# Two-layer forward pass: differential attention, then an RWKV-style recurrent layer

A Trainium2 kernel in Tile, and a series of changes to it. Each change is traced through the code, then its result is given.

`layer0` projects norm-weighted tokens head by head with split F32R matmuls (`mm3`), applies rotary tables and two-map softmax attention on TensorE, ScalarE and VectorE, and writes the residual stream to `g.xd` in DRAM. `layer1` walks 16 channel pairs: `stage1` builds decay and Gram tiles, `t_solve` and `t_combine` invert the per-chunk triangular systems, `scan_pair` carries the state over 8 chunks, and `group_norm` and `gate` finish a pair. Different pairs are in flight at once, with all but the last two pairs' gated rows passing through `g.yd2` until the output projection. Tags with one to sixteen slots hold the SBUF tiles, and matmul results go to tagged PSUM tiles. Tracked dependencies on tiles, SBUF and DRAM alike, order the engines, while `high_priority` and `issue_after` only shape the schedule.

## The kernel

This version passes the check below.

~~~python
import math
from contextlib import ExitStack
import numpy as np
import concourse.bacc as _bacc
import concourse.bass as bass
import concourse.tile as tile
from concourse import mybir
from concourse._compat import with_exitstack
from concourse.bass_utils import run_bass_kernel_spmd
from concourse.masks import make_identity
F32 = mybir.dt.float32
F32R = mybir.dt.float32r
I32 = mybir.dt.int32
AF = mybir.ActivationFunctionType
ALU = mybir.AluOpType
AX = mybir.AxisListType
PSUM = bass.MemoryType.PSUM
DRAM = bass.MemoryType.DRAM
P = 128
D = 2048
T = 512
KT = D // P
NT = T // P
NH = 8
EPS = 1e-6
LAMBDA_INIT = 0.8 - 0.6 * math.exp(0.0)
NEG = -3.0e38
class Ctx:
    pass
AHEAD = 1000000
def ahead(offset):
    def deco(f):
        def g_(g, *a, **k):
            with g.tc.high_priority(offset=offset):
                return f(g, *a, **k)
        return g_
    return deco
urgent = ahead(AHEAD)
def rsqrt(g, out, v, n, tag):
    nc = g.nc
    sh = g.small.tile([P, n], I32, name="rs_i", tag=tag + "i")
    t = g.small.tile([P, n], F32, name="rs_t", tag=tag + "t")
    nc.vector.tensor_single_scalar(sh[:], v.bitcast(I32), 1, ALU.logical_shift_right)
    nc.vector.tensor_scalar(sh[:], sh[:], -1.0, float(0x5F3759DF), ALU.mult, ALU.add)
    y = sh[:].bitcast(F32)
    for i in range(3):
        nc.vector.tensor_mul(t[:], y, y)
        nc.vector.scalar_tensor_tensor(t[:], t[:], -0.5, v, ALU.mult, ALU.mult)
        o = out if i == 2 else y
        nc.vector.scalar_tensor_tensor(o, t[:], 1.5, y, ALU.add, ALU.mult)
@urgent
def split_w(g, parts, kg, cols, k0):
    nc = g.nc
    raw = g.wraw.tile([P, kg, cols], F32, name="wraw", tag="wraw")
    at = 0
    for w, c0, n in parts:
        with g.tc.issue_after(g.last) if g.last else ExitStack():
            ld = nc.sync.dma_start(
                out=raw[:, :, at : at + n],
                in_=w[k0 * P : (k0 + kg) * P, c0 : c0 + n].rearrange("(k p) c -> p k c", p=P),
            )
        at += n
    g.last = g.last and ld.ins
    hi = g.wh.tile([P, kg, cols], F32R, name="wh", tag="wh")
    lo = g.wl.tile([P, kg, cols], F32R, name="wl", tag="wl")
    nc.scalar.copy(hi[:], raw[:])
    nc.vector.tensor_sub(lo[:], raw[:], hi[:].bitcast(F32))
    return hi, lo
def qk_cols(aps, h):
    win = aps["da_w_in"][0]
    return [(win, h * 256, 256), (win, D + h * 256, 256)]
def mm3(nc, out, aH, aL, bH, bL, start, stop):
    nc.tensor.matmul(out, aH, bH, start=start, stop=False)
    nc.tensor.matmul(out, aH, bL, start=False, stop=False)
    nc.tensor.matmul(out, aL, bH, start=False, stop=stop)
def unit_tok(g, aH, aL, parts, cols, npp=NT, more=None):
    nc = g.nc
    pts = [g.pp.tile([P, 512], F32, name="pp", tag="pp") if t < npp else
           g.ps.tile([P, 512], F32, name="pt", tag="pb", bufs=2) for t in range(NT)]
    KG = 1024 // cols
    for k0 in range(0, KT, KG):
        wh, wl = g.first.pop(0) if g.first else split_w(g, parts, KG, cols, k0)
        if more:
            more(k0 + 2 * KG)
        for t in range(NT):
            for k in range(KG):
                kk = k0 + k
                s = slice(t * P, (t + 1) * P)
                mm3(nc, pts[t][:, :cols], aH[kk][:, s], aL[kk][:, s], wh[:, k, :], wl[:, k, :],
                    kk == 0, kk == KT - 1)
    return pts
def load_rows(g, pieces, rows):
    nc = g.nc
    t = g.tmpc.tile([P, P], F32, name="prow", tag="junk", bufs=2)
    for r0, n, ap in pieces:
        nc.sync.dma_start(out=t[r0 : r0 + n, :], in_=ap)
    ps = g.ps.tile([P, 512], F32, name="prp", tag="pb")
    nc.tensor.transpose(ps[:, :rows], t[:rows, :], g.ident[:rows, :rows])
    o = g.const.tile([P, rows], F32, name=f"prm{pieces[0][2].tensor.name}")
    nc.vector.tensor_copy(o[:], ps[:, :rows])
    return o
def rope_tables(g, aps):
    nc = g.nc
    c, tmp = g.lc, g.tmpc
    pos_i = tmp.tile([P, NT], I32, name="pos_i")
    nc.sync.dma_start(out=pos_i[:], in_=aps["positions"].rearrange("o (t p) -> (o p) t", p=P),)
    pos = tmp.tile([P, NT], F32, name="pos")
    nc.vector.tensor_copy(pos[:], pos_i[:])
    inv = tmp.tile([P, 64], F32, name="inv")
    nc.sync.dma_start(out=inv[:], in_=aps["inv_freq"].partition_broadcast(P))
    ang = tmp.tile([P, NT, 64], F32, name="ang")
    for t in range(NT):
        nc.vector.tensor_scalar(ang[:, t, :], inv[:], pos[:, t : t + 1], None, ALU.mult)
    n = tmp.tile([P, NT, 64], F32, name="nturn")
    MAGIC = 12582912.0
    nc.vector.tensor_scalar(n[:], ang[:], 1.0 / (2 * math.pi), MAGIC, ALU.mult, ALU.add)
    nc.vector.tensor_scalar(n[:], n[:], MAGIC, None, ALU.subtract)
    rest = 2 * math.pi
    for bits in (4, 12, 20, None):
        part = rest if bits is None else math.floor(rest * 2 ** (bits - 2)) / 2 ** (bits - 2)
        rest -= part
        nc.vector.scalar_tensor_tensor(ang[:], n[:], -part, ang[:], ALU.mult, ALU.add)
    nc.vector.tensor_scalar(ang[:], ang[:], math.pi, -math.pi, ALU.min, ALU.max)
    sn = tmp.tile([P, NT, 64], F32, name="sn")
    cs = tmp.tile([P, NT, 64], F32, name="cs")
    nc.scalar.activation(sn[:], ang[:], AF.Sin)
    nc.scalar.activation(cs[:], ang[:], AF.Sin, scale=0.5)
    nc.vector.tensor_mul(cs[:], cs[:], cs[:])
    nc.vector.tensor_scalar(cs[:], cs[:], -2.0, 1.0, ALU.mult, ALU.add)
    g.C = c.tile([P, NT, 2, P], F32, name="ropeC")
    g.S = c.tile([P, NT, 2, P], F32, name="ropeS")
    for i, nm in enumerate(("da_q_gain", "da_k_gain")):
        gn = tmp.tile([P, P], F32, name="gain" + nm)
        nc.sync.dma_start(out=gn[:], in_=aps[nm][0].partition_broadcast(P))
        for t in range(NT):
            nc.vector.tensor_mul(g.C[:, t, i, 0:64], cs[:, t, :], gn[:, 0:64])
            nc.vector.tensor_mul(g.C[:, t, i, 64:128], cs[:, t, :], gn[:, 64:128])
            nc.vector.scalar_tensor_tensor(g.S[:, t, i, 0:64], sn[:, t, :], -1.0, gn[:, 64:128],
                                           ALU.mult, ALU.mult)
            nc.vector.tensor_mul(g.S[:, t, i, 64:128], sn[:, t, :], gn[:, 0:64])
def lambda_full(g, aps):
    nc = g.nc
    e = []
    for i in (1, 2):
        a = g.tmpc.tile([P, P], F32, name=f"lq{i}")
        b = g.tmpc.tile([P, P], F32, name=f"lk{i}")
        nc.sync.dma_start(out=a[:], in_=aps[f"da_lam_q{i}"][0].partition_broadcast(P))
        nc.sync.dma_start(out=b[:], in_=aps[f"da_lam_k{i}"][0].partition_broadcast(P))
        nc.vector.tensor_mul(a[:], a[:], b[:])
        s = g.tmpc.tile([P, 1], F32, name=f"ls{i}")
        nc.vector.reduce_sum(s[:], a[:], AX.X)
        nc.scalar.activation(s[:], s[:], AF.Exp)
        e.append(s)
    g.neglam = g.const.tile([P, 1], F32, name="neglam")
    nc.vector.tensor_sub(g.neglam[:], e[1][:], e[0][:])
    nc.vector.tensor_scalar(g.neglam[:], g.neglam[:], LAMBDA_INIT, None, ALU.subtract)
def head_qk(g, h, qk):
    nc, w = g.nc, g.work
    qkT = w.tile([P, 4, T], F32, name="qkT", tag="qkT", bufs=2)
    sq = g.small.tile([P, NT, 2], F32, name="sq", tag="sq")
    for t in range(NT):
        ps = qk[t][:].rearrange("p (a b c) -> p a b c", a=2, b=2)
        ss = g.small.tile([P, 4], F32, name="ss", tag="ss")
        junk = w.tile([P, P], F32, name="junk", tag="junk", bufs=2)
        for c in range(4):
            nc.scalar.activation(junk[:], qk[t][:, c * P : (c + 1) * P], AF.Square,
                                 scale=g.rstd0[:, t : t + 1], accum_out=ss[:, c : c + 1])
        t1 = w.tile([P, 512], F32, name="t1", tag="t1", bufs=2)
        t2 = w.tile([P, 512], F32, name="t2", tag="t2", bufs=2)
        t1v = t1[:].rearrange("p (a b c) -> p a b c", a=2, b=2)
        t2v = t2[:].rearrange("p (a b c) -> p a b c", a=2, b=2)
        def tab(x, lo, hi):
            return x[:, t, :, None, lo:hi].to_broadcast([P, 2, 2, hi - lo])
        nc.vector.tensor_mul(t1v, ps, tab(g.C, 0, P))
        nc.vector.tensor_mul(t2v[:, :, :, 0:64], ps[:, :, :, 64:128], tab(g.S, 0, 64))
        nc.vector.tensor_mul(t2v[:, :, :, 64:128], ps[:, :, :, 0:64], tab(g.S, 64, 128))
        nc.vector.tensor_add(t1[:], t1[:], t2[:])
        nc.vector.tensor_scalar(ss[:], ss[:], 1.0 / P, EPS, ALU.mult, ALU.add)
        rr = g.small.tile([P, 4], F32, name="rr", tag="rr")
        rsqrt(g, rr[:], ss[:], 4, "r4")
        nc.vector.tensor_scalar(rr[:], rr[:], g.rstd0[:, t : t + 1], None, ALU.mult)
        nc.vector.tensor_scalar(sq[:, t, :], rr[:, 0:2], P ** -0.5, None, ALU.mult)
        for c in (2, 3):
            nc.scalar.activation(t1[:, c * P : (c + 1) * P], t1[:, c * P : (c + 1) * P], AF.Copy,
                                 scale=rr[:, c : c + 1])
        pt = g.ps.tile([P, 512], F32, name="pt", tag="pb")
        for c in range(4):
            nc.tensor.transpose(pt[:, c * P : (c + 1) * P], t1[:, c * P : (c + 1) * P], g.ident[:])
        nc.scalar.copy(qkT[:, :, t * P : (t + 1) * P], pt[:].rearrange("p (c q) -> p c q", c=4))
    return qkT, sq
def head_vg(g, h, vg):
    nc, w = g.nc, g.work
    V = w.tile([P, NT, 256], F32, name="V", tag="V", bufs=2)
    G = w.tile([P, NT, 256], F32, name="G", tag="G", bufs=2)
    for t in range(NT):
        nc.scalar.activation(V[:, t, :], vg[t][:, 0:256], AF.Copy, scale=g.rstd0[:, t : t + 1])
        th = w.tile([P, 256], F32, name="th", tag="th", bufs=2)
        nc.scalar.activation(th[:], vg[t][:, 256:512], AF.Tanh, scale=g.hrstd0[:, t : t + 1])
        gs = w.tile([P, 256], F32, name="gs", tag="gs", bufs=2)
        nc.vector.scalar_tensor_tensor(gs[:], vg[t][:, 256:512], g.rstd0[:, t : t + 1], g.subw[:],
                                       ALU.mult, ALU.mult)
        nc.vector.scalar_tensor_tensor(G[:, t, :], th[:], 1.0, gs[:], ALU.add, ALU.mult)
    return V, G
def head_attention(g, h, qkT, sq, V, G):
    nc, w = g.nc, g.work
    yT = w.tile([P, 2, T], F32, name="yTh", tag="yTh", bufs=2)
    for t in range(NT):
        N = (t + 1) * P
        mx = g.small.tile([P, 2], F32, name="mx", tag="mx")
        nb = g.small.tile([P, 2], F32, name="nb", tag="nb")
        sm = g.small.tile([P, 2], F32, name="sm", tag="sm")
        pr = []
        for c in range(2):
            s = g.ps.tile([P, 512], F32, name="sc", tag="pa", bufs=2)
            nc.tensor.matmul(s[:, :N], qkT[:, c, t * P : (t + 1) * P], qkT[:, 2 + c, 0:N],
                             start=True, stop=True)
            nc.vector.tensor_tensor_reduce(
                out=s[:, :N], in0=s[:, :N], in1=g.mask[:, (NT - 1 - t) * P :], scale=1.0, scalar=NEG,
                op0=ALU.add, op1=ALU.max, accum_out=mx[:, c : c + 1])
            nc.vector.scalar_tensor_tensor(nb[:, c : c + 1], mx[:, c : c + 1], -1.0, sq[:, t, c : c + 1],
                                           ALU.mult, ALU.mult)
            p_ = w.tile([P, 512], F32, name=f"p{c}", tag=f"p{c}", bufs=2)
            nc.scalar.activation(p_[:, :N], s[:, :N], AF.Exp, bias=nb[:, c : c + 1],
                                 scale=sq[:, t, c : c + 1], accum_out=sm[:, c : c + 1])
            pr.append(p_)
        r = g.small.tile([P, 2], F32, name="r", tag="r")
        nc.vector.reciprocal(r[:], sm[:])
        rho = g.small.tile([P, 1], F32, name="rho", tag="rho")
        nc.vector.scalar_tensor_tensor(rho[:], sm[:, 0:1], r[:, 1:2], g.neglam[:], ALU.mult, ALU.mult)
        a = w.tile([P, 512], F32, name="a", tag="a", bufs=2)
        nc.vector.scalar_tensor_tensor(a[:, :N], pr[1][:, :N], rho[:], pr[0][:, :N], ALU.mult, ALU.add)
        pt = g.ps.tile([P, 512], F32, name="pt", tag="pb")
        for b in range(t + 1):
            nc.tensor.transpose(pt[:, b * P : (b + 1) * P], a[:, b * P : (b + 1) * P], g.ident[:])
        at = w.tile([P, 512], F32, name="at", tag="at", bufs=2)
        nc.vector.tensor_copy(at[:, :N], pt[:, :N])
        o = g.ps.tile([P, 512], F32, name="o", tag="pc")
        for b in range(t + 1):
            m = nc.tensor.matmul(o[:, :256], at[:, b * P : (b + 1) * P], V[:, b, :], start=b == 0, stop=b == t)
        with g.tc.issue_after(m.ins):
            g.pending()
        junk = w.tile([P, 256], F32, name="junko", tag="junko", bufs=2)
        so = g.small.tile([P, 1], F32, name="so", tag="so")
        nc.scalar.activation(junk[:], o[:, :256], AF.Square, scale=r[:, 0:1], accum_out=so[:])
        nc.vector.tensor_scalar(so[:], so[:], 1.0 / 256, EPS, ALU.mult, ALU.add)
        ro = g.small.tile([P, 1], F32, name="ro", tag="ro")
        rsqrt(g, ro[:], so[:], 1, "r1")
        nc.vector.tensor_mul(ro[:], ro[:], r[:, 0:1])
        y = w.tile([P, 256], F32, name="y", tag="y", bufs=2)
        nc.vector.scalar_tensor_tensor(y[:], o[:, :256], ro[:], G[:, t, :], ALU.mult, ALU.mult)
        def finish(t=t, y=y):
            pt = g.ps.tile([P, 512], F32, name="pt", tag="pb")
            for b in range(2):
                nc.tensor.transpose(pt[:, b * P : (b + 1) * P], y[:, b * P : (b + 1) * P], g.ident[:])
            nc.scalar.copy(yT[:, :, t * P : (t + 1) * P], pt[:, :256].rearrange("p (c q) -> p c q", c=2))
            if t == NT - 1:
                nc.scalar.dma_start(
                    out=g.yd[h * 256 : (h + 1) * 256, :].rearrange("(c p) t -> p c t", p=P), in_=yT[:])
        g.pending = finish
def split_row(g, yr):
    nc = g.nc
    hh = g.hp.tile([P, T], F32R, name="hH", tag="hH")
    hl = g.hp.tile([P, T], F32R, name="hL", tag="hL")
    nc.scalar.copy(hh[:], yr[:])
    nc.vector.tensor_sub(hl[:], yr[:], hh[:].bitcast(F32))
    return hh, hl
def split_rows(g, src, tags, n=KT):
    out = []
    for k in range(n):
        yr = g.work.tile([P, T], F32, name="yr", tag=tags[k % 2], bufs=2)
        g.nc.sync.dma_start(out=yr[:], in_=src[k * P : (k + 1) * P, :])
        out.append(split_row(g, yr))
    return out
def layer0(g, aps):
    nc, tc = g.nc, g.tc
    lx = ExitStack()
    g.lc = lx.enter_context(tc.tile_pool(name="lc0", bufs=1))
    with ExitStack() as cx:
        tmpc = cx.enter_context(tc.tile_pool(name="tmpc", bufs=1))
        xp = cx.enter_context(tc.tile_pool(name="xp", bufs=1))
        g.tmpc = tmpc
        xs = []
        ss = g.const.tile([P, NT], F32, name="ss0")
        for cb in range(4):
            for t in range(NT):
                xt = xp.tile([P, 512], F32, name=f"x{t}_{cb}")
                with tc.high_priority(offset=AHEAD), tc.issue_after(g.last) if g.last else ExitStack():
                    g.last = nc.sync.dma_start(
                        out=xt[:], in_=aps["x"][0, t * P : (t + 1) * P, cb * 512 : (cb + 1) * 512]).ins
                xs.append(xt)
            if cb == 0:
                with tc.high_priority(offset=AHEAD):
                    g.prm_a = load_rows(g, [(0, 32, aps["norm_w"].rearrange("l (k p) -> (l k) p", p=P))], 32)
            if cb < 2:
                g.first.append(split_w(g, qk_cols(aps, 0), 2, 512, 2 * cb))
        g.last = None
        g.hH, g.hL = [], []
        def more(n):
            for k in range(len(g.hH), min(n, KT)):
                ps = g.ps.tile([P, 512], F32, name="xT", tag="pa", bufs=2)
                cb, c0 = k // 4, k % 4 * P
                for t in range(NT):
                    nc.tensor.transpose(ps[:, t * P : (t + 1) * P], xs[cb * NT + t][:, c0 : c0 + P], g.ident[:])
                make_h(g, ps, k)
        qk0 = unit_tok(g, g.hH, g.hL, qk_cols(aps, 0), 512, more=more)
        sc = g.tmpc.tile([P, NT, 4], F32, name="ssc")
        for t in range(NT):
            for cb in range(4):
                junk = xp.tile([P, 512], F32, name="junkx", tag="junkx")
                nc.scalar.activation(junk[:], xs[cb * NT + t][:], AF.Square, accum_out=sc[:, t, cb : cb + 1])
        nc.vector.reduce_sum(ss[:], sc[:], AX.X)
        nc.vector.tensor_scalar(ss[:], ss[:], 1.0 / D, EPS, ALU.mult, ALU.add)
        g.rstd0 = g.const.tile([P, NT], F32, name="rstd0")
        g.hrstd0 = g.const.tile([P, NT], F32, name="hrstd0")
        rsqrt(g, g.rstd0[:], ss[:], NT, "r4")
        nc.vector.tensor_scalar(g.hrstd0[:], g.rstd0[:], 0.5, None, ALU.mult)
        rope_tables(g, aps)
        lambda_full(g, aps)
        g.subw = g.lc.tile([P, 256], F32, name="subw")
        nc.sync.dma_start(out=g.subw[:], in_=aps["da_subln_w"][0].partition_broadcast(P))
        nc.vector.tensor_scalar(g.subw[:], g.subw[:], 0.5 * (1.0 - LAMBDA_INIT), None, ALU.mult)
        g.mask = g.lc.tile([P, T], F32, name="mask")
        nc.gpsimd.memset(g.mask[:], 0.0)
        nc.gpsimd.affine_select(out=g.mask[:], in_=g.mask[:], compare_op=ALU.is_ge, fill=NEG,
                                base=(NT - 1) * P, pattern=[[-1, T]], channel_multiplier=1)
    with ExitStack() as cx:
        g.work = cx.enter_context(tc.tile_pool(name="work", bufs=2))
        win = aps["da_w_in"][0]
        for h in range(NH):
            qk = unit_tok(g, g.hH, g.hL, qk_cols(aps, h), 512) if h else qk0
            qk = head_qk(g, h, qk)
            if h:
                head_attention(g, h - 1, *heads)
            vg = unit_tok(g, g.hH, g.hL, [(win, 2 * D + h * 256, 256), (win, 3 * D + h * 256, 256)], 512)
            heads = qk + head_vg(g, h, vg)
            if h == 1:
                g.tmpc = g.work
                rwkv_consts(g, aps)
        head_attention(g, h, *heads)
        g.pending()
        yH, yL = zip(*split_rows(g, g.yd, ("t1", "t2")))
        g.ssx = g.const.tile([P, NT, 4], F32, name="ssx")
        g.hH, g.hL = [], []
        for cb in range(4):
            cs = slice(cb * 512, (cb + 1) * 512)
            pts = unit_tok(g, yH, yL, [(aps["da_w_out"][0], cb * 512, 512)], 512)
            if cb < 2:
                xq = g.work.tile([P, NT, 512], F32, name="xq", tag="qkT", bufs=2)
                xs = [xq[:, t, :] for t in range(NT)]
            else:
                tags = ("t1", "t2") if cb == 2 else ("p0", "p1")
                xs = [g.work.tile([P, 512], F32, name="xr", tag=tags[t % 2], bufs=2)[:] for t in range(NT)]
            for t in range(NT):
                xr = xs[t]
                nc.sync.dma_start(out=xr, in_=aps["x"][0, t * P : (t + 1) * P, cs])
                nc.vector.tensor_add(xr, xr, pts[t][:])
                nc.scalar.dma_start(out=g.xd[t * P : (t + 1) * P, cs], in_=xr)
                junk = g.work.tile([P, 512], F32, name="junkx", tag="a", bufs=2)
                nc.scalar.activation(junk[:], xr, AF.Square, accum_out=g.ssx[:, t, cb : cb + 1])
            for k in range(4):
                ps = g.ps.tile([P, 512], F32, name="pt", tag="pb")
                for t in range(NT):
                    nc.tensor.transpose(ps[:, t * P : (t + 1) * P], xs[t][:, k * P : (k + 1) * P], g.ident[:])
                make_h(g, ps, KT + cb * 4 + k)
    lx.close()
def make_h(g, ps, col):
    nc = g.nc
    hh = g.hp.tile([P, T], F32R, name="hH", tag="hH")
    hl = g.hp.tile([P, T], F32R, name="hL", tag="hL")
    w = g.prm_a[:, col : col + 1]
    nc.scalar.activation(hh[:], ps[:], AF.Copy, scale=w)
    nc.vector.scalar_tensor_tensor(hl[:], ps[:], w, hh[:].bitcast(F32), ALU.mult, ALU.subtract)
    g.hH.append(hh)
    g.hL.append(hl)
def split_act(g, src, pool, tag):
    nc = g.nc
    hh = pool.tile(list(src.shape), F32R, name="sH" + tag, tag=tag + "H", bufs=1)
    hl = pool.tile(list(src.shape), F32R, name="sL" + tag, tag=tag + "L", bufs=1)
    nc.scalar.copy(hh[:], src)
    nc.vector.tensor_sub(hl[:], src, hh[:].bitcast(F32))
    return hh, hl
def unit_chan(g, parts, cols, step=P):
    nc = g.nc
    n = cols // step
    pts = [g.pp.tile([P, 512], F32, name="pp", tag="pp") for _ in range(n)]
    KG = 8 if cols == P else 4
    for k0 in range(0, KT, KG):
        wh, wl = split_w(g, parts, KG, cols, k0)
        for c in range(n):
            s = slice(c * step, (c + 1) * step)
            for k in range(KG):
                kk = k0 + k
                mm3(nc, pts[c][:step, :], wh[:, k, s], wl[:, k, s], g.hH[kk][:], g.hL[kk][:],
                    kk == 0, kk == KT - 1)
    return pts
@urgent
def shift_mix(g, ps, rows, mu, omu, tag, bufs=2):
    nc, w = g.nc, g.work
    p_ = w.tile([P, T + 1], F32, name="pmix", tag="pmix", bufs=1)
    o_ = w.tile([P, T], F32, name="mix" + tag, tag=tag, bufs=bufs)
    nc.gpsimd.memset(p_[:rows, 0:1], 0.0)
    nc.vector.tensor_mul(p_[:rows, 1:], ps[:rows, :], g.rb[:rows, :])
    nc.scalar.activation(o_[:rows, :], p_[:rows, 1:], AF.Copy, scale=omu)
    nc.vector.scalar_tensor_tensor(o_[:rows, :], p_[:rows, 0:T], mu, o_[:rows, :], ALU.mult, ALU.add)
    return o_
C = 64
NC_ = T // C
HALF = 32
NG = 4
RK = 96
DECAY = math.exp(-0.5)
GN_EPS = 64e-5
def rwkv_consts(g, aps):
    nc, c = g.nc, g.const
    r16 = lambda ap: ap.rearrange("(j p) -> j p", p=P)
    rows = [aps["rw_w0"][0], aps["rw_a0"][0], aps["rw_k_k"][0], aps["rw_k_a"][0],
            aps["rw_r_k"][0].rearrange("h n -> (h n)"), aps["rw_gn_w"][0], aps["rw_gn_b"][0]]
    pb = load_rows(g, [(16 * i, 16, r16(r)) for i, r in enumerate(rows)], 112)
    g.mu = load_rows(g, [(0, 64, r16(aps["rw_mu"][0, 0 : 4 * D]))], 64)
    t = g.tmpc.tile([2, RK], F32, name="mut", tag="junk", bufs=2)
    nc.sync.dma_start(out=t[:], in_=aps["rw_mu"][0, 4 * D :].rearrange("(j p) -> j p", p=RK))
    ps = g.ps.tile([P, 512], F32, name="pt", tag="pb")
    nc.tensor.transpose(ps[:RK, :2], t[:], g.ident[:2, :2])
    g.mut = c.tile([RK, 2], F32, name="mut2")
    nc.vector.tensor_copy(g.mut[:], ps[:RK, :2])
    g.omu = c.tile([P, 64], F32, name="omu")
    g.omut = c.tile([RK, 2], F32, name="omut")
    nc.vector.tensor_scalar(g.omu[:], g.mu[:], -1.0, 1.0, ALU.mult, ALU.add)
    nc.vector.tensor_scalar(g.omut[:], g.mut[:], -1.0, 1.0, ALU.mult, ALU.add)
    g.prm = {}
    for nm, i, a, b in (("hw0", 0, 0.5, 0.0), ("ha0", 1, 0.5, 0.0), ("kk", 2, 1.0, 0.0), ("nkk", 2, -1.0, 0.0),
                        ("hkk", 2, 0.5, 0.0), ("hka", 3, 0.5, 0.0), ("omka", 3, -0.5, 1.0),
                        ("hrk", 4, 0.5, 0.0), ("hgw", 5, 0.5, 0.0), ("hgb", 6, 0.5, 0.0)):
        o = c.tile([P, 16], F32, name="prm_" + nm)
        nc.vector.tensor_scalar(o[:], pb[:, 16 * i : 16 * i + 16], a, b, ALU.mult, ALU.add)
        g.prm[nm] = o
def rwkv_masks(g):
    nc, c = g.nc, g.lc
    g.rmask = c.tile([P, NC_, C], F32, name="rmask")
    nc.gpsimd.memset(g.rmask[:], 1.0)
    nc.gpsimd.memset(g.rmask[:, :, 0:1], 0.0)
    g.gmask = c.tile([P, P], F32, name="gmask")
    nc.gpsimd.memset(g.gmask[:], 1.0)
    for lo in (0, C):
        r = slice(lo, lo + C)
        nc.gpsimd.affine_select(out=g.gmask[r, 0:C], in_=g.gmask[r, 0:C], compare_op=ALU.is_ge, fill=0.0,
                                base=-1, pattern=[[1, C]], channel_multiplier=-1)
        nc.gpsimd.affine_select(out=g.gmask[r, C:P], in_=g.gmask[r, C:P], compare_op=ALU.is_ge, fill=0.0,
                                base=0, pattern=[[1, C]], channel_multiplier=-1)
    g.hdec = c.tile([P, 1], F32, name="hdec")
    nc.gpsimd.memset(g.hdec[:], -0.5 * DECAY)
    g.bones = c.tile([P, P], F32, name="bones")
    nc.gpsimd.memset(g.bones[:], 0.0)
    nc.gpsimd.memset(g.bones[0:C, 0:C], 1.0)
    nc.gpsimd.memset(g.bones[C:P, C:P], 1.0)
    g.ones = c.tile([P, P], F32R, name="ones")
    nc.vector.tensor_copy(g.ones[:], g.bones[:])
class Pair:
    pass
def mus(g, i, j):
    n = i * 16 + j
    return g.mu[:, n : n + 1], g.omu[:, n : n + 1]
def sum_channels(g, out, ones, x):
    h, l = split_act(g, x[:], g.work, "x")
    g.nc.tensor.matmul(out, ones, h[:], start=True, stop=False)
    g.nc.tensor.matmul(out, ones, l[:], start=False, stop=True)
def stage1(g, j, r, k, up):
    nc, w = g.nc, g.work
    p = Pair()
    col = lambda n: g.prm[n][:, j : j + 1]
    ch = lambda ap: ap.rearrange("p (c t) -> p c t", c=NC_)
    th = []
    for i, nm in enumerate(("hw0", "ha0")):
        (uH, uL), (xH, xL) = up, g.dwda[i]
        ps = g.ps.tile([P, 512], F32, name="pt", tag="pb", bufs=2)
        mm3(nc, ps[:], uH[:, i, :], uL[:, i, :], xH[:], xL[:], True, True)
        o = w.tile([P, T], F32, name=f"th{i}", tag=f"th{i}", bufs=1)
        nc.scalar.activation(o[:], ps[:], AF.Tanh, bias=col(nm), scale=0.5)
        th.append(o)
    lw, tha = th
    nc.scalar.activation(lw[:], lw[:], AF.Identity, bias=g.hdec[:], scale=-0.5 * DECAY)
    l = w.tile([P, NC_, C], F32, name="l", tag="l", bufs=1)
    nc.vector.tensor_tensor_scan(l[:].rearrange("p c t -> p (c t)"), g.rmask[:].rearrange("p c t -> p (c t)"),
                                 lw[:], 0.0, ALU.mult, ALU.add)
    m = g.small.tile([P, NC_], F32, name="m", tag="m")
    nc.vector.tensor_scalar(m[:], l[:, :, C - 1], 0.5, None, ALU.mult)
    E = w.tile([P, NC_, C + 1], F32, name="E", tag="E", bufs=1)
    nc.vector.tensor_sub(l[:], l[:], m[:, :, None].to_broadcast([P, NC_, C]))
    nc.scalar.activation(E[:, :, 0], m[:], AF.Exp, scale=-1.0)
    nc.scalar.activation(E[:, :, 1:], l[:], AF.Exp)
    nc.scalar.activation(l[:], l[:], AF.Exp, scale=-1.0)
    p.gam = g.small.tile([P, NC_], F32, name="gam", tag="gam")
    nc.vector.tensor_add(p.gam[:, 0 : NC_ - 1], m[:, 0 : NC_ - 1], m[:, 1:NC_])
    nc.scalar.activation(p.gam[:, 0 : NC_ - 1], p.gam[:, 0 : NC_ - 1], AF.Exp)
    k2 = w.tile([P, T], F32, name="k2", tag="f", bufs=1)
    nc.scalar.activation(k2[:], k[:], AF.Square, scale=col("kk"))
    ps = g.ps.tile([P, 512], F32, name="pt", tag="pb", bufs=2)
    sum_channels(g, ps[:2, :], g.ones[:, 0 : P : C], k2)
    ss = w.tile([2, T], F32, name="ssl", tag="thg", bufs=1)
    nc.scalar.copy(ss[:], ps[:2, :])
    for half in range(2):
        nc.scalar.dma_start(
            out=g.ltd[j % 2, half, :, :, HALF, :],
            in_=ss[:].rearrange("h (c b t) -> h c b t", c=NC_, b=2)[:, :, half, :])
    p.AR = w.tile([P, NC_, 2, C], F32, name="AR", tag="AR", bufs=2)
    BK = w.tile([P, NC_, 2, C], F32, name="BK", tag="BK", bufs=1)
    nc.vector.scalar_tensor_tensor(p.AR[:, :, 0, :], ch(k[:]), col("nkk"), E[:, :, 0:C], ALU.mult, ALU.mult)
    nc.vector.tensor_mul(p.AR[:, :, 1, :], ch(r[:]), E[:, :, 1:])
    f = w.tile([P, T], F32, name="f", tag="f", bufs=1)
    nc.scalar.activation(f[:], tha[:], AF.Identity, bias=col("omka"), scale=col("hka"))
    nc.vector.scalar_tensor_tensor(tha[:], tha[:], 1.0, k[:], ALU.add, ALU.mult)
    nc.vector.tensor_mul(f[:], f[:], k[:])
    for h, r_ in ((0, slice(0, C)), (1, slice(C, P))):
        nc.vector.scalar_tensor_tensor(BK[r_, :, h, :], ch(tha[r_, :]), col("hkk")[r_, :], l[r_, :, :],
                                       ALU.mult, ALU.mult)
        nc.vector.tensor_mul(BK[r_, :, 1 - h, :], ch(f[r_, :]), l[r_, :, :])
    nc.vector.scalar_tensor_tensor(r[:], r[:], col("hrk"), f[:], ALU.mult, ALU.mult)
    p.rf = r
    p.G = w.tile([P, 2, NC_, P], F32, name="G1", tag="G1", bufs=2)
    p.BKT = w.tile([P, NC_, P], F32, name="BKT", tag="BKT", bufs=2)
    for c0 in range(0, NC_, 4):
        gp = [g.ps.tile([P, 512], F32, name="pt", tag="pb", bufs=2), g.ps.tile([P, 512], F32, name="pt", tag="pb", bufs=2)]
        for i in range(4):
            for h, r_ in ((0, slice(0, C)), (1, slice(C, P))):
                nc.tensor.matmul(gp[h][:, i * P : (i + 1) * P], BK[r_, c0 + i, :, :], p.AR[r_, c0 + i, :, :],
                                 start=True, stop=True)
        for h in range(2):
            nc.vector.tensor_mul(p.G[:, h, c0 : c0 + 4, :], gp[h][:].rearrange("p (u t) -> p u t", u=4),
                                 g.gmask[:, None, :].to_broadcast([P, 4, P]))
    for c0 in range(0, NC_, 4):
        ps = g.ps.tile([P, 512], F32, name="pt", tag="pb", bufs=2)
        for i in range(4):
            nc.tensor.transpose(ps[:, i * P : (i + 1) * P], BK[:, c0 + i].rearrange("p s t -> p (s t)"), g.ident[:])
        nc.scalar.copy(p.BKT[:, c0 : c0 + 4], ps[:].rearrange("p (c k) -> p c k", c=4))
    for half in range(2):
        for h in range(2):
            q0 = h * C + half * HALF
            nc.scalar.dma_start(
                out=g.ltd[j % 2, half, h, :, 0:HALF].rearrange("c s t -> s c t"),
                in_=p.G[q0 : q0 + HALF, h, :, half * HALF : (half + 1) * HALF])
    return p
@ahead(AHEAD // 4)
def t_solve(g, j, p):
    nc, w = g.nc, g.work
    NQ = HALF // NG
    LT = w.tile([P, HALF + 1, HALF], F32, name="LT", tag="LT", bufs=1)
    Tm = w.tile([P, NQ, HALF], F32, name="Tm", tag="Tm", bufs=1)
    tmp = w.tile([P, NQ * HALF], F32, name="tmpl", tag="tmpl", bufs=1)
    for i in range(NG):
        nc.sync.dma_start(out=LT[i * 32 : i * 32 + 32], in_=g.ltd[j % 2].rearrange("b h c s t -> (b h c) s t"))
    n2 = LT[:, HALF, :]
    nc.vector.tensor_scalar(n2, n2, 1e-24, None, ALU.max)
    nc.vector.reciprocal(n2, n2)
    nc.gpsimd.memset(Tm[:], 0.0)
    tf = Tm[:].rearrange("p q t -> p (q t)")
    for i in range(NG):
        nc.gpsimd.memset(tf[i * 32 : i * 32 + 32, i :: HALF + NG], 1.0)
    for i in range(HALF - 1):
        n, s = HALF - 1 - i, i // NG + 1
        tt = tmp[:, : n * s].rearrange("p (a b) -> p a b", a=s)
        nc.vector.scalar_tensor_tensor(tt, LT[:, i : i + 1, i + 1 :].to_broadcast([P, s, n]), n2[:, i : i + 1],
                                       Tm[:, 0:s, i : i + 1].to_broadcast([P, s, n]), ALU.mult, ALU.mult)
        nc.vector.tensor_add(Tm[:, 0:s, i + 1 :], Tm[:, 0:s, i + 1 :], tt)
    nc.vector.tensor_mul(Tm[:], Tm[:], n2[:, None, :].to_broadcast([P, NQ, HALF]))
    nc.sync.dma_start(out=g.td[j % 2].rearrange("q l t -> l q t"), in_=Tm[:])
    p.TT = w.tile([P, NC_, C], F32, name="TT", tag="TT", bufs=2)
    for h in range(2):
        for half in range(2):
            o, l0 = half * HALF, half * 16 + h * NC_
            nc.sync.dma_start(
                out=p.TT[h * C + o : h * C + o + HALF, :, o : o + HALF],
                in_=g.td[j % 2].rearrange("q (g l) t -> (q g) l t", g=NG)[:, l0 : l0 + NC_, :])
        nc.gpsimd.memset(p.TT[h * C + HALF : h * C + C, :, 0:HALF], 0.0)
def t_combine(g, j, p):
    nc, w = g.nc, g.work
    T1 = w.tile([P, NC_, HALF], F32, name="T1", tag="T1", bufs=1)
    X = w.tile([P, NC_, HALF], F32, name="X", tag="X", bufs=1)
    px = g.ps.tile([P, 512], F32, name="px", tag="pd", bufs=1)
    N = NC_ * HALF
    nc.vector.transpose(T1[:], p.TT[:, :, 0:HALF])
    for h in range(2):
        b0 = h * C
        lo, hi = slice(b0, b0 + HALF), slice(b0 + HALF, b0 + C)
        for c in range(NC_):
            nc.tensor.matmul(px[hi, c * HALF : (c + 1) * HALF], p.G[lo, h, c, HALF:C], T1[lo, c, :],
                             start=True, stop=True, tile_position=(b0, b0 + HALF))
        nc.scalar.copy(X[hi], px[hi, :N].rearrange("p (c s) -> p c s", c=NC_))
    for h in range(2):
        b0 = h * C
        lo, hi = slice(b0, b0 + HALF), slice(b0 + HALF, b0 + C)
        for c in range(NC_):
            nc.tensor.matmul(px[lo, N + c * HALF : N + (c + 1) * HALF], X[hi, c, :], p.TT[hi, c, HALF:C],
                             start=True, stop=True, tile_position=(b0 + HALF, b0))
        nc.scalar.copy(p.TT[lo, :, HALF:C], px[lo, N:].rearrange("p (c s) -> p c s", c=NC_))
        r_ = slice(b0, b0 + C)
        nc.scalar.copy(p.G[r_, h, :, 0:C], p.AR[r_, :, 0, :])
def stage_v(g, j, p, vps):
    nc, w = g.nc, g.work
    col = lambda n: g.prm[n][:, j : j + 1]
    ps = g.ps.tile([P, 512], F32, name="pt", tag="pd", bufs=1)
    sum_channels(g, ps[:], g.ones[:], p.rf)
    p.bv = w.tile([P, T], F32, name="bv", tag="bv", bufs=2)
    nc.scalar.copy(p.bv[:], ps[:])
    v = shift_mix(g, vps, P, *mus(g, 2, j), "v", 1)
    nc.vector.tensor_mul(p.bv[:], p.bv[:], v[:])
    p.VS = w.tile([P, NC_, 2, C], F32, name="VS", tag="VS", bufs=2)
    ps = g.ps.tile([P, 512], F32, name="pt", tag="pd", bufs=1)
    for t in range(NT):
        nc.tensor.transpose(ps[:, t * P : (t + 1) * P], v[:, t * P : (t + 1) * P], g.ident[:])
    pv = ps[:].rearrange("p (t h n) -> p t h n", t=NT, h=2)
    for h in range(2):
        for par in range(2):
            nc.scalar.copy(p.VS[(1 - h) * C : (2 - h) * C, par : NC_ : 2, h, :], pv[par * C : par * C + C, :, h, :])
def gate(g, j, p, gps, last=False):
    nc, w = g.nc, g.work
    gt = shift_mix(g, gps, P, *mus(g, 3, j), "v", 1)
    th = w.tile([P, T], F32, name="thg", tag="thg", bufs=1)
    nc.scalar.activation(th[:], gt[:], AF.Tanh, scale=0.5)
    nc.vector.scalar_tensor_tensor(gt[:], th[:], 1.0, gt[:], ALU.add, ALU.mult)
    nc.vector.tensor_mul(gt[:], gt[:], p.y[:])
    if last:
        return split_row(g, gt)
    nc.scalar.dma_start(out=g.yd2[j * P : (j + 1) * P, :], in_=gt[:])
@ahead(AHEAD // 2)
def scan_pair(g, j, p):
    nc, w = g.nc, g.work
    H = ((0, slice(0, C)), (1, slice(C, P)))
    Y = p.Y = [g.ps.tile([P, 512], F32, name="Y", tag="pc", bufs=2) for _ in range(2)]
    for c in range(NC_):
        o = slice((c % 2) * C, (c % 2) * C + C)
        yo = slice((c // 2) * C, (c // 2) * C + C)
        sm = g.ps.tile([P, 3, C], F32, name="sm", tag="pa", bufs=1)
        def wmm(h, r_):
            kr = slice(0, P) if c else slice((1 - h) * C, (2 - h) * C)
            return nc.tensor.matmul(sm[r_, 0, :], p.G[kr, h, c, 0:C], p.VS[kr, c, h, :], start=True, stop=True)
        m = wmm(*H[1])
        with g.tc.issue_after(m.ins):
            wmm(*H[0])
            if c:
                for h, r_ in H:
                    nc.tensor.matmul(Y[h][o, yo], p.AR[r_, c, 1, :], p.VS[r_, c, h, :], start=True, stop=False)
        rhs = w.tile([P, C], F32, name="rhs", tag="rhs", bufs=2)
        nc.scalar.copy(rhs[:], sm[:, 0, :])
        if 0 < c < NC_ - 1:
            Sg = w.tile([P, C], F32, name="Sg", tag="Sg", bufs=2)
            for h, r_ in H:
                nc.scalar.activation(Sg[r_, :], p.VS[r_, c, h, :], AF.Copy, scale=p.gam[r_, c : c + 1])
        for h, r_ in H:
            nc.tensor.matmul(sm[r_, 1, :], p.TT[r_, c, :], rhs[r_, :], start=True, stop=True)
        nc.scalar.copy(p.VS[0:C, c, 0, :], sm[0:C, 1, :])
        nc.scalar.copy(p.VS[C:P, c, 1, :], sm[C:P, 1, :])
        def ymm(h):
            return nc.tensor.matmul(Y[h][o, yo], p.G[:, h, c, C:P], p.VS[:, c, h, :], start=c == 0, stop=True)
        if c < NC_ - 1:
            def smm(h, r_):
                return nc.tensor.matmul(sm[r_, 2, :], p.BKT[:, c, r_], p.VS[:, c, h, :], start=True, stop=True)
            m = smm(*H[1])
            with g.tc.issue_after(m.ins):
                smm(*H[0])
                ymm(0)
                ymm(1)
            for h, r_ in H:
                if c:
                    nc.vector.scalar_tensor_tensor(p.VS[r_, c + 1, h, :], sm[r_, 2, :], p.gam[r_, c : c + 1],
                                                   Sg[r_, :], ALU.mult, ALU.add)
                else:
                    nc.vector.tensor_scalar(p.VS[r_, c + 1, h, :], sm[r_, 2, :], p.gam[r_, c : c + 1], None, ALU.mult)
        else:
            m = ymm(1)
            with g.tc.issue_after(m.ins):
                ymm(0)
def group_norm(g, j, p):
    nc, w, Y = g.nc, g.work, p.Y
    NG = 2 * NT
    s1 = g.small.tile([P, NT, 2], F32, name="s1", tag="s1")
    yc = w.tile([P, NG, C], F32, name="yc", tag="yc", bufs=1)
    for h in range(2):
        yg = Y[h][:, : NT * C].rearrange("p (t n) -> p t n", t=NT)
        nc.vector.reduce_sum(s1[:, :, h], yg, AX.X)
        nc.vector.tensor_scalar(s1[:, :, h], s1[:, :, h], 1.0 / C, None, ALU.mult)
        nc.vector.tensor_sub(yc[:, h::2, :], yg, s1[:, :, h : h + 1].to_broadcast([P, NT, C]))
    sq = w.tile([P, NG, C], F32, name="ysq", tag="thg", bufs=1)
    nc.scalar.activation(sq[:], yc[:], AF.Square)
    var = g.small.tile([P, NG], F32, name="var", tag="var")
    nc.vector.reduce_sum(var[:], sq[:], AX.X)
    nc.vector.tensor_scalar(var[:], var[:], 1.0 / C, GN_EPS, ALU.mult, ALU.add)
    rs = g.small.tile([P, NG], F32, name="rsg", tag="rsg")
    rsqrt(g, rs[:], var[:], NG, "r8")
    nc.vector.tensor_mul(yc[:], yc[:], rs[:, :, None].to_broadcast([P, NG, C]))
    ps = g.ps.tile([P, 512], F32, name="pt", tag="pd", bufs=1)
    for t in range(NT):
        nc.tensor.transpose(ps[:, t * P : (t + 1) * P], yc[:, 2 * t : 2 * t + 2, :].rearrange("p h n -> p (h n)"),
                            g.ident[:])
    y = p.y = w.tile([P, T], F32, name="yf", tag="yf", bufs=2)
    nc.scalar.activation(y[:], ps[:], AF.Identity, bias=g.prm["hgb"][:, j : j + 1], scale=g.prm["hgw"][:, j : j + 1])
    nc.vector.tensor_add(y[:], y[:], p.bv[:])
def layer1(g, aps):
    nc, tc = g.nc, g.tc
    with ExitStack() as cx:
        g.lc = cx.enter_context(tc.tile_pool(name="lc1", bufs=1))
        g.work = cx.enter_context(tc.tile_pool(name="work1", bufs=2))
        rwkv_masks(g)
        w = g.work
        win = aps["rw_w_in"][0]
        ss = g.small.tile([P, NT], F32, name="ss1", tag="ss1", bufs=1)
        nc.vector.reduce_sum(ss[:], g.ssx[:], AX.X)
        nc.vector.tensor_scalar(ss[:], ss[:], 1.0 / D, EPS, ALU.mult, ALU.add)
        rs = g.small.tile([P, NT], F32, name="rs1", tag="rs1", bufs=1)
        rsqrt(g, rs[:], ss[:], NT, "r4")
        ps = g.ps.tile([P, 512], F32, name="pt", tag="pb", bufs=2)
        for t in range(NT):
            rep = w.tile([P, P], F32, name="rep", tag="X", bufs=1)
            nc.vector.tensor_copy(rep[:], rs[:, t : t + 1].to_broadcast([P, P]))
            nc.tensor.transpose(ps[:, t * P : (t + 1) * P], rep[:], g.ident[:])
        g.rb = g.lc.tile([P, T], F32, name="rb")
        nc.vector.tensor_copy(g.rb[:], ps[:])
        pts = unit_chan(g, [(win, 4 * D, 2 * RK)], 2 * RK, RK)
        g.dwda = []
        for i in range(2):
            m = shift_mix(g, pts[i], RK, g.mut[:, i : i + 1], g.omut[:, i : i + 1], "r")
            if i == 0:
                nc.scalar.activation(m[:RK, :], m[:RK, :], AF.Tanh)
            g.dwda.append(split_act(g, m[:RK, :], g.lc, f"dd{i}"))
        pairs = []
        for j in range(D // P):
            c0 = j * P
            u = g.wraw.tile([RK, 2, P], F32, name="upw", tag="wraw")
            nc.sync.dma_start(out=u[:, 0, :], in_=aps["rw_decay_up"][0, :, c0 : c0 + P])
            nc.sync.dma_start(out=u[:, 1, :], in_=aps["rw_iclr_up"][0, :, c0 : c0 + P])
            up = split_act(g, u[:], w, "up")
            def proj(i, j=j):
                return unit_chan(g, [(win, i * D + j * P, P)], P)[0]
            r = shift_mix(g, proj(0), P, *mus(g, 0, j), "r")
            k = shift_mix(g, proj(1), P, *mus(g, 1, j), "k")
            p = stage1(g, j, r, k, up)
            t_solve(g, j, p)
            pairs.append(p)
            if j:
                if j > 1:
                    group_norm(g, j - 2, pairs[j - 2])
                t_combine(g, j - 1, pairs[j - 1])
            stage_v(g, j, p, proj(2))
            if j:
                scan_pair(g, j - 1, pairs[j - 1])
            if j > 1:
                gate(g, j - 2, pairs[j - 2], proj(3, j - 2))
        group_norm(g, j - 1, pairs[j - 1])
        t_combine(g, j, p)
        scan_pair(g, j, p)
        group_norm(g, j, p)
        gps = [proj(3, i) for i in (j - 1, j)]
        rows = split_rows(g, g.yd2, ("r", "k"), j - 1)
        yH, yL = zip(*rows, *[gate(g, i, pairs[i], gps[i - j + 1], True) for i in (j - 1, j)])
        for cb in range(4):
            cs = slice(cb * 512, (cb + 1) * 512)
            pts = unit_tok(g, yH, yL, [(aps["rw_w_out"][0], cb * 512, 512)], 512, 2)
            for t in range(NT):
                xr = w.tile([P, 512], F32, name="xr1", tag="rk"[t % 2], bufs=2)
                nc.sync.dma_start(out=xr[:], in_=g.xd[t * P : (t + 1) * P, cs])
                nc.vector.tensor_add(xr[:], xr[:], pts[t][:])
                nc.scalar.dma_start(out=aps["out"][t * P : (t + 1) * P, cs], in_=xr[:])
@with_exitstack
def body(ctx, tc, nc, aps):
    g = Ctx()
    g.nc, g.tc = nc, tc
    g.last, g.first = None, []
    g.pending = lambda: None
    g.const = ctx.enter_context(tc.tile_pool(name="const", bufs=1))
    g.hp = ctx.enter_context(tc.tile_pool(name="hp", bufs=16))
    g.wraw = ctx.enter_context(tc.tile_pool(name="wrawp", bufs=3))
    g.wh = ctx.enter_context(tc.tile_pool(name="whp", bufs=2))
    g.wl = ctx.enter_context(tc.tile_pool(name="wlp", bufs=2))
    g.small = ctx.enter_context(tc.tile_pool(name="small", bufs=3))
    dr = ctx.enter_context(tc.tile_pool(name="dr", bufs=1, space=DRAM))
    g.yd = dr.tile([D, T], F32, name="yd")
    g.yd2 = dr.tile([D, T], F32, name="yd2")
    g.xd = aps["x1"] if "x1" in aps else dr.tile([T, D], F32, name="xd")
    g.ltd = dr.tile([2, 2, 2, NC_, HALF + 1, HALF], F32, name="ltd")
    g.td = dr.tile([2, HALF // NG, P, HALF], F32, name="td")
    g.ident = g.const.tile([P, P], F32, name="ident")
    make_identity(nc, g.ident)
    for n, layer in ((4, layer0), (2, layer1)):
        with tc.tile_pool(name="pp", bufs=n, space=PSUM) as g.pp, \
                tc.tile_pool(name="ps", bufs=1, space=PSUM) as g.ps:
            layer(g, aps)
_INS = ["x", "positions", "norm_w", "da_w_in", "da_q_gain", "da_k_gain", "da_lam_q1", "da_lam_k1", "da_lam_q2",
        "da_lam_k2", "da_subln_w", "da_w_out", "rw_w_in", "rw_mu", "rw_w0", "rw_decay_up", "rw_a0", "rw_iclr_up",
        "rw_k_k", "rw_k_a", "rw_r_k", "rw_gn_w", "rw_gn_b", "rw_w_out"]
def kernel(**inputs):
    nc = _bacc.Bacc("TRN2", target_bir_lowering=False, num_devices=1)
    arrays, aps = {}, {}
    given = {n: np.ascontiguousarray(inputs[n]) for n in _INS}
    given["inv_freq"] = (np.float32(10000.0) ** (-np.arange(0, P, 2, dtype=np.float32) / np.float32(P))).astype(
        np.float32)
    for n, a in given.items():
        arrays[f"in_{n}_dram"] = a
        aps[n] = nc.dram_tensor(f"in_{n}_dram", a.shape, mybir.dt.from_np(a.dtype), kind="ExternalInput").ap()
    aps["out"] = nc.dram_tensor("out_0_dram", (T, D), F32, kind="ExternalOutput").ap()
    with tile.TileContext(nc) as tc:
        body(tc, nc, aps)
    r = run_bass_kernel_spmd(nc, [arrays], core_ids=[0])
    return r.results[0]["out_0_dram"].reshape(1, T, D)
~~~

## The check

Each version is built for the chip and then run in the instruction-level simulator with its race detector on. The run must end, and the outputs must be finite and agree with the reference within bounds. A version can fail by a data race (a PSUM bank conflict among them), a semaphore race, a deadlock, NaN or inf, wrong values, a read of memory that it has not written, or a refusal by the build. The simulator fills memory that was never written with NaN and refuses most reads of bytes that still belong to an earlier tile. Tile gives a tile its slot at its first write; tiles of one tag take their slots in the order in which the code first writes them, while other ready work may be reordered; a deadlock over slots is found when the kernel is built.

## Change 1, to the kernel above

~~~diff
--- before.py
+++ after.py
@@ -453,17 +453,11 @@
     nc.gpsimd.memset(g.bones[:], 0.0)
     nc.gpsimd.memset(g.bones[0:C, 0:C], 1.0)
     nc.gpsimd.memset(g.bones[C:P, C:P], 1.0)
-    g.ones = c.tile([P, P], F32R, name="ones")
-    nc.vector.tensor_copy(g.ones[:], g.bones[:])
 class Pair:
     pass
 def mus(g, i, j):
     n = i * 16 + j
     return g.mu[:, n : n + 1], g.omu[:, n : n + 1]
-def sum_channels(g, out, ones, x):
-    h, l = split_act(g, x[:], g.work, "x")
-    g.nc.tensor.matmul(out, ones, h[:], start=True, stop=False)
-    g.nc.tensor.matmul(out, ones, l[:], start=False, stop=True)
 def stage1(g, j, r, k, up):
     nc, w = g.nc, g.work
     p = Pair()
@@ -495,7 +489,7 @@
     k2 = w.tile([P, T], F32, name="k2", tag="f", bufs=1)
     nc.scalar.activation(k2[:], k[:], AF.Square, scale=col("kk"))
     ps = g.ps.tile([P, 512], F32, name="pt", tag="pb", bufs=2)
-    sum_channels(g, ps[:2, :], g.ones[:, 0 : P : C], k2)
+    nc.tensor.matmul(ps[:2, :], g.bones[:, 0 : P : C], k2[:], start=True, stop=True)
     ss = w.tile([2, T], F32, name="ssl", tag="thg", bufs=1)
     nc.scalar.copy(ss[:], ps[:2, :])
     for half in range(2):
@@ -597,8 +591,10 @@
 def stage_v(g, j, p, vps):
     nc, w = g.nc, g.work
     col = lambda n: g.prm[n][:, j : j + 1]
+    rkd = g.small.tile([P, P], F32, name="rkd", tag="rkd", bufs=2)
+    nc.scalar.activation(rkd[:], g.bones[:], AF.Copy, scale=col("hrk"))
     ps = g.ps.tile([P, 512], F32, name="pt", tag="pd", bufs=1)
-    sum_channels(g, ps[:], g.ones[:], p.rf)
+    nc.tensor.matmul(ps[:], rkd[:], p.rf[:], start=True, stop=True)
     p.bv = w.tile([P, T], F32, name="bv", tag="bv", bufs=2)
     nc.scalar.copy(p.bv[:], ps[:])
     v = shift_mix(g, vps, P, *mus(g, 2, j), "v", 1)
@@ -613,7 +609,7 @@
             nc.scalar.copy(p.VS[(1 - h) * C : (2 - h) * C, par : NC_ : 2, h, :], pv[par * C : par * C + C, :, h, :])
 def gate(g, j, p, gps, last=False):
     nc, w = g.nc, g.work
-    gt = shift_mix(g, gps, P, *mus(g, 3, j), "v", 1)
+    gt = shift_mix(g, gps, P, *mus(g, 3, j), "g", 1)
     th = w.tile([P, T], F32, name="thg", tag="thg", bufs=1)
     nc.scalar.activation(th[:], gt[:], AF.Tanh, scale=0.5)
     nc.vector.scalar_tensor_tensor(gt[:], th[:], 1.0, gt[:], ALU.add, ALU.mult)
@@ -679,7 +675,7 @@
         nc.vector.reduce_sum(s1[:, :, h], yg, AX.X)
         nc.vector.tensor_scalar(s1[:, :, h], s1[:, :, h], 1.0 / C, None, ALU.mult)
         nc.vector.tensor_sub(yc[:, h::2, :], yg, s1[:, :, h : h + 1].to_broadcast([P, NT, C]))
-    sq = w.tile([P, NG, C], F32, name="ysq", tag="thg", bufs=1)
+    sq = w.tile([P, NG, C], F32, name="ysq", tag="ysq", bufs=1)
     nc.scalar.activation(sq[:], yc[:], AF.Square)
     var = g.small.tile([P, NG], F32, name="var", tag="var")
     nc.vector.reduce_sum(var[:], sq[:], AX.X)
~~~

The change replaces the split-precision `sum_channels` by single F32 matmuls against `g.bones` or a scaled copy `rkd`, and gives `gate`'s `gt` and `group_norm`'s `sq` their own tags. Two things are to be checked: whether the `hrk` factor enters the bonus sum exactly once across `stage1` and `stage_v`, and whether the tiles tagged "g", "ysq" and "rkd" fit in SBUF beside the rest.

`rwkv_consts` builds `g.prm["hrk"]` as 0.5 times `rw_r_k`. `stage1` still executes `nc.vector.scalar_tensor_tensor(r[:], r[:], col("hrk"), f[:], ALU.mult, ALU.mult)`, so `p.rf` holds r·hrk·f. `stage_v` then scales row i of `g.bones` by hrk[i] into `rkd`, and `nc.tensor.matmul(ps[:], rkd[:], p.rf[:], start=True, stop=True)` contracts over those rows. Each 64-channel sum therefore adds hrk²·r·f: the weight is 0.25·rw_r_k² where 0.5·rw_r_k is due.

Dropping "xH" and "xL" frees 4,096 bytes per partition of `work1`; "g" and "ysq" take 2,048 each, so the pool stays at 99,520. "rkd" adds 1,024 to `small`, and `g.ones` gives back 512. The other pools then hold 113,152. The Trainium skill's page "SBUF — State Buffer" leaves about 208 KiB, or 212,992 bytes, after the DMA scratch, so about 99,840 remain and `work1` fits.

Nothing rescales `p.bv` before it is multiplied by `v` and added into `p.y`. The squared factor reaches the output.

Verdict: it gives wrong values.

Result: the version gave wrong values.

~~~text
output 0 (1, 512, 2048): relative error 2.534e-02 (under 2e-2 is asked for); farthest at (0, 504, 985): -2.598888397216797 for -3.3318066596984863
~~~

## Change 2, to the kernel above

~~~diff
--- before.py
+++ after.py
@@ -27,7 +27,7 @@
 NEG = -3.0e38
 class Ctx:
     pass
-AHEAD = 1000000
+AHEAD, SCAN, SOLVE = 2000, 3000, 4000
 def ahead(offset):
     def deco(f):
         def g_(g, *a, **k):
@@ -621,7 +621,7 @@
     if last:
         return split_row(g, gt)
     nc.scalar.dma_start(out=g.yd2[j * P : (j + 1) * P, :], in_=gt[:])
-@ahead(AHEAD // 2)
+@ahead(SCAN)
 def scan_pair(g, j, p):
     nc, w = g.nc, g.work
     H = ((0, slice(0, C)), (1, slice(C, P)))
~~~

The change lowers `AHEAD` from 1000000 to 2000, defines `SCAN` and `SOLVE`, and runs `scan_pair` at offset `SCAN`, leaving `t_solve` at `AHEAD // 4`. Two things are to be checked: whether tiles sharing a tag, such as "wraw" and "pmix", get their slots under the new priorities without a cycle of waits, and whether tracked dependencies alone order `scan_pair` after `t_solve` and `t_combine`.

The three "wraw" slots are written by `split_w` and by the `upw` load, and each tile's last reader, a `tensor_sub`, stands in the code before the next tile. "pmix" has one slot, and `shift_mix` ends with the `scalar_tensor_tensor` that reads it last. "wh" and "wl" have two; the matmuls on a tile precede the `split_w` two further on. The two "pc" tiles of `Y` are read by the previous pair's `group_norm`, called before `scan_pair`. First writes within a tag keep code order at any priority. So for the earliest instruction not yet placed, its inputs and every access to the tile it displaces are already placed, and it can go. One place differs: the `make_h` tiles in `layer0`'s last loop displace `yH` and `yL` tiles that the `unit_tok` calls of later `cb` still read. Those calls need no new "hH", "hL" or "pb" tile, and the tags of `xs` have slots for all four `cb`, so they can go first. No circle closes.

`scan_pair` reads `p.TT`, written by `t_solve` and `t_combine`, and `p.G[kr, h, c, 0:C]`, overwritten by `nc.scalar.copy(p.G[r_, h, :, 0:C], p.AR[r_, :, 0, :])`. Both are tracked read-after-write edges. Offset 3000 against `AHEAD // 4` = 500 ranks only ready instructions, and each matmul becomes ready only behind the writes of what it reads.

Verdict: it passes the check.

Result: the version passed the check.

## Change 3, on top of change 2

~~~diff
--- before.py
+++ after.py
@@ -455,6 +455,7 @@
     nc.gpsimd.memset(g.bones[C:P, C:P], 1.0)
     g.ones = c.tile([P, P], F32R, name="ones")
     nc.vector.tensor_copy(g.ones[:], g.bones[:])
+LAG = 3
 class Pair:
     pass
 def mus(g, i, j):
@@ -514,7 +515,7 @@
         nc.vector.scalar_tensor_tensor(BK[r_, :, h, :], ch(tha[r_, :]), col("hkk")[r_, :], l[r_, :, :],
                                        ALU.mult, ALU.mult)
         nc.vector.tensor_mul(BK[r_, :, 1 - h, :], ch(f[r_, :]), l[r_, :, :])
-    nc.vector.scalar_tensor_tensor(r[:], r[:], col("hrk"), f[:], ALU.mult, ALU.mult)
+    nc.vector.tensor_mul(r[:], r[:], f[:])
     p.rf = r
     p.G = w.tile([P, 2, NC_, P], F32, name="G1", tag="G1", bufs=2)
     p.BKT = w.tile([P, NC_, P], F32, name="BKT", tag="BKT", bufs=2)
@@ -539,7 +540,7 @@
                 out=g.ltd[j % 2, half, h, :, 0:HALF].rearrange("c s t -> s c t"),
                 in_=p.G[q0 : q0 + HALF, h, :, half * HALF : (half + 1) * HALF])
     return p
-@ahead(AHEAD // 4)
+@ahead(SOLVE)
 def t_solve(g, j, p):
     nc, w = g.nc, g.work
     NQ = HALF // NG
@@ -599,10 +600,10 @@
     col = lambda n: g.prm[n][:, j : j + 1]
     ps = g.ps.tile([P, 512], F32, name="pt", tag="pd", bufs=1)
     sum_channels(g, ps[:], g.ones[:], p.rf)
-    p.bv = w.tile([P, T], F32, name="bv", tag="bv", bufs=2)
-    nc.scalar.copy(p.bv[:], ps[:])
     v = shift_mix(g, vps, P, *mus(g, 2, j), "v", 1)
-    nc.vector.tensor_mul(p.bv[:], p.bv[:], v[:])
+    p.y = w.tile([P, T], F32, name="y", tag="y", bufs=4)
+    nc.vector.tensor_mul(p.y[:], ps[:], v[:])
+    nc.scalar.activation(p.y[:], p.y[:], AF.Identity, bias=col("hgb"))
     p.VS = w.tile([P, NC_, 2, C], F32, name="VS", tag="VS", bufs=2)
     ps = g.ps.tile([P, 512], F32, name="pt", tag="pd", bufs=1)
     for t in range(NT):
@@ -691,9 +692,7 @@
     for t in range(NT):
         nc.tensor.transpose(ps[:, t * P : (t + 1) * P], yc[:, 2 * t : 2 * t + 2, :].rearrange("p h n -> p (h n)"),
                             g.ident[:])
-    y = p.y = w.tile([P, T], F32, name="yf", tag="yf", bufs=2)
-    nc.scalar.activation(y[:], ps[:], AF.Identity, bias=g.prm["hgb"][:, j : j + 1], scale=g.prm["hgw"][:, j : j + 1])
-    nc.vector.tensor_add(y[:], y[:], p.bv[:])
+    nc.vector.scalar_tensor_tensor(p.y[:], ps[:], g.prm["hgw"][:, j : j + 1], p.y[:], ALU.mult, ALU.add)
 def layer1(g, aps):
     nc, tc = g.nc, g.tc
     with ExitStack() as cx:
@@ -742,15 +741,19 @@
             stage_v(g, j, p, proj(2))
             if j:
                 scan_pair(g, j - 1, pairs[j - 1])
-            if j > 1:
-                gate(g, j - 2, pairs[j - 2], proj(3, j - 2))
+            if j >= LAG:
+                gate(g, j - LAG, pairs[j - LAG], proj(3, j - LAG))
         group_norm(g, j - 1, pairs[j - 1])
         t_combine(g, j, p)
         scan_pair(g, j, p)
-        group_norm(g, j, p)
+        for i in range(KT - LAG, KT - 2):
+            gate(g, i, pairs[i], proj(3, i))
         gps = [proj(3, i) for i in (j - 1, j)]
         rows = split_rows(g, g.yd2, ("r", "k"), j - 1)
-        yH, yL = zip(*rows, *[gate(g, i, pairs[i], gps[i - j + 1], True) for i in (j - 1, j)])
+        rows.append(gate(g, j - 1, pairs[j - 1], gps[0], True))
+        group_norm(g, j, p)
+        rows.append(gate(g, j, p, gps[1], True))
+        yH, yL = zip(*rows)
         for cb in range(4):
             cs = slice(cb * 512, (cb + 1) * 512)
             pts = unit_tok(g, yH, yL, [(aps["rw_w_out"][0], cb * 512, 512)], 512, 2)
~~~

The change runs `t_solve` at `SOLVE`, accumulates the bonus and group norm in one `p.y`, delays `gate` by `LAG` pairs, reorders the tail, and multiplies `r` by `f` alone in `stage1`. Two things are to be checked: whether the four "y" slots cover each `p.y` from `stage_v` to its `gate`, and whether the bonus in `p.y` carries every factor the reference has.

`stage_v` of pair j first writes its "y" tile at `nc.vector.tensor_mul(p.y[:], ps[:], v[:])`. `gate` reads it last in iteration j + 3, after `stage_v` of pair j + 3, so pairs j to j + 3 are live together: four tiles for `bufs=4`. Pair j + 4 is written one iteration later. The tail gates pairs 13, 14 and 15 and opens no new "y" tile. The slots cover every `p.y`.

`g.prm["hrk"]`, half of `rw_r_k`, had one reader: the `stage1` line that multiplied it into `r`. That line is now `nc.vector.tensor_mul(r[:], r[:], f[:])`. Downstream, `sum_channels(g, ps[:], g.ones[:], p.rf)` contracts with `g.ones`, a copy of `g.bones` whose entries are 0 and 1. After that `p.y` takes only `v`, `hgb` and the normalised scan output times `hgw`.

No line reads "hrk" any more. Each head sums r·f with weight 1, where every channel owes 0.5·rw_r_k; the 0.5 belongs to the doubled gate factor `th` + 1. The bonus is wrong for every head and token.

Verdict: it gives wrong values.

Result: the version gave wrong values.

~~~text
output 0 (1, 512, 2048): relative error 5.089e-01 (under 2e-2 is asked for); farthest at (0, 14, 1988): -19.55626678466797 for -6.2103352546691895
~~~

## Change 4, on top of change 2

~~~diff
--- before.py
+++ after.py
@@ -455,6 +455,7 @@
     nc.gpsimd.memset(g.bones[C:P, C:P], 1.0)
     g.ones = c.tile([P, P], F32R, name="ones")
     nc.vector.tensor_copy(g.ones[:], g.bones[:])
+LAG = 3
 class Pair:
     pass
 def mus(g, i, j):
@@ -539,7 +540,7 @@
                 out=g.ltd[j % 2, half, h, :, 0:HALF].rearrange("c s t -> s c t"),
                 in_=p.G[q0 : q0 + HALF, h, :, half * HALF : (half + 1) * HALF])
     return p
-@ahead(AHEAD // 4)
+@ahead(SOLVE)
 def t_solve(g, j, p):
     nc, w = g.nc, g.work
     NQ = HALF // NG
@@ -599,10 +600,10 @@
     col = lambda n: g.prm[n][:, j : j + 1]
     ps = g.ps.tile([P, 512], F32, name="pt", tag="pd", bufs=1)
     sum_channels(g, ps[:], g.ones[:], p.rf)
-    p.bv = w.tile([P, T], F32, name="bv", tag="bv", bufs=2)
-    nc.scalar.copy(p.bv[:], ps[:])
     v = shift_mix(g, vps, P, *mus(g, 2, j), "v", 1)
-    nc.vector.tensor_mul(p.bv[:], p.bv[:], v[:])
+    p.y = w.tile([P, T], F32, name="y", tag="y", bufs=4)
+    nc.vector.tensor_mul(p.y[:], ps[:], v[:])
+    nc.scalar.activation(p.y[:], p.y[:], AF.Identity, bias=col("hgb"))
     p.VS = w.tile([P, NC_, 2, C], F32, name="VS", tag="VS", bufs=2)
     ps = g.ps.tile([P, 512], F32, name="pt", tag="pd", bufs=1)
     for t in range(NT):
@@ -691,9 +692,7 @@
     for t in range(NT):
         nc.tensor.transpose(ps[:, t * P : (t + 1) * P], yc[:, 2 * t : 2 * t + 2, :].rearrange("p h n -> p (h n)"),
                             g.ident[:])
-    y = p.y = w.tile([P, T], F32, name="yf", tag="yf", bufs=2)
-    nc.scalar.activation(y[:], ps[:], AF.Identity, bias=g.prm["hgb"][:, j : j + 1], scale=g.prm["hgw"][:, j : j + 1])
-    nc.vector.tensor_add(y[:], y[:], p.bv[:])
+    nc.vector.scalar_tensor_tensor(p.y[:], ps[:], g.prm["hgw"][:, j : j + 1], p.y[:], ALU.mult, ALU.add)
 def layer1(g, aps):
     nc, tc = g.nc, g.tc
     with ExitStack() as cx:
@@ -742,15 +741,19 @@
             stage_v(g, j, p, proj(2))
             if j:
                 scan_pair(g, j - 1, pairs[j - 1])
-            if j > 1:
-                gate(g, j - 2, pairs[j - 2], proj(3, j - 2))
+            if j >= LAG:
+                gate(g, j - LAG, pairs[j - LAG], proj(3, j - LAG))
         group_norm(g, j - 1, pairs[j - 1])
         t_combine(g, j, p)
         scan_pair(g, j, p)
-        group_norm(g, j, p)
+        for i in range(KT - LAG, KT - 2):
+            gate(g, i, pairs[i], proj(3, i))
         gps = [proj(3, i) for i in (j - 1, j)]
         rows = split_rows(g, g.yd2, ("r", "k"), j - 1)
-        yH, yL = zip(*rows, *[gate(g, i, pairs[i], gps[i - j + 1], True) for i in (j - 1, j)])
+        rows.append(gate(g, j - 1, pairs[j - 1], gps[0], True))
+        group_norm(g, j, p)
+        rows.append(gate(g, j, p, gps[1], True))
+        yH, yL = zip(*rows)
         for cb in range(4):
             cs = slice(cb * 512, (cb + 1) * 512)
             pts = unit_tok(g, yH, yL, [(aps["rw_w_out"][0], cb * 512, 512)], 512, 2)
~~~

The change runs `t_solve` at `SOLVE`, accumulates the bonus and group norm in one `p.y` allocated in `stage_v`, delays `gate` by `LAG` pairs and reorders the tail. Two things are to be checked: whether the four "y" slots cover each `p.y` from `stage_v` to its `gate`, and whether the tail gates every remaining pair after its `group_norm` and before its rows are used.

`stage_v` of pair j first writes its "y" tile, `group_norm` updates it in iteration j + 2, and `gate` reads it last in iteration j + 3, behind `stage_v` of pair j + 3. At that point pairs j to j + 3 are live, four tiles for `bufs=4`. Pair j + 4 comes an iteration later and takes pair j's slot after its `gate`. The four tiles take the 8,192 bytes that two "bv" and two "yf" took. `hgb` enters once, in `stage_v`, and `hgw` once, in `group_norm`.

Inside the loop `gate` runs for j = 3 to 15, hence pairs 0 to 12. `range(KT - LAG, KT - 2)` is 13 alone, and pair 13 was normalised in iteration 15. So all 14 blocks that `split_rows` reads have a writer, and the tracked write of `g.yd2` orders the read.

Pair 14 is normalised right after the loop, before its `gate`; pair 15 by `group_norm(g, j, p)` between the two `rows.append` lines. That makes 14 + 2 = 16 rows, in channel order, for the 16 "hH" slots, whose old tiles were last read by the projections in `gps`.

Verdict: it passes the check.

Result: the version passed the check.

## Change 5, on top of change 4

~~~diff
--- before.py
+++ after.py
@@ -746,14 +746,10 @@
         group_norm(g, j - 1, pairs[j - 1])
         t_combine(g, j, p)
         scan_pair(g, j, p)
-        for i in range(KT - LAG, KT - 2):
-            gate(g, i, pairs[i], proj(3, i))
+        group_norm(g, j, p)
         gps = [proj(3, i) for i in (j - 1, j)]
         rows = split_rows(g, g.yd2, ("r", "k"), j - 1)
-        rows.append(gate(g, j - 1, pairs[j - 1], gps[0], True))
-        group_norm(g, j, p)
-        rows.append(gate(g, j, p, gps[1], True))
-        yH, yL = zip(*rows)
+        yH, yL = zip(*rows, *[gate(g, i, pairs[i], gps[i - j + 1], True) for i in (j - 1, j)])
         for cb in range(4):
             cs = slice(cb * 512, (cb + 1) * 512)
             pts = unit_tok(g, yH, yL, [(aps["rw_w_out"][0], cb * 512, 512)], 512, 2)
~~~

The change rewrites the tail of `layer1`: it removes the loop of `gate` calls after the last `scan_pair`, moves the last `group_norm` ahead of the final projections, and gates the last two pairs in one list. Two things are to be checked: whether the two "pp" slots suffice for the projections held in `gps`, and whether every row of `g.yd2` that `split_rows` reads has been written by a `gate`.

`body` opens "pp" with two slots for `layer1`. Each `proj` takes one, and the `tensor_mul` in `shift_mix` reads it out before the tile two further on is written. After the loop no earlier projection is still unread. `gps` then holds exactly two, and both `gate` calls read them before `unit_tok` writes "pp" again. Moving `group_norm(g, j, p)` ahead needs `Y` and `p.y` of pair 15, which `scan_pair` and `stage_v` have already produced. The slots suffice.

`gate` stores into `g.yd2` only when `last` is false. The loop calls it under `if j >= LAG:` with `LAG` = 3, so j = 3 to 15 covers pairs 0 to 12, rows 0 to 1663. The tail gates pairs 14 and 15 with `True`, which returns `split_row` and stores nothing.

With j = 15, `split_rows(g, g.yd2, ("r", "k"), j - 1)` reads 14 blocks, k = 0 to 13. Block 13, rows 1664 to 1791, has no writer anywhere, so its load has no write to wait for and fetches NaN in all 128 by 512 elements. On a chip, leftover DRAM bytes would enter every output through `yH[13]`.

Verdict: it produces NaN or inf.

Result: the version produced NaN or inf.

~~~text
NonfiniteError: yd2_76 has 65536 nan elements, 100%
~~~
